# A change to a kernel

A Trainium2 kernel in raw Bass. Each change is traced through the code before it is run; then its result is given, and at the end why.

## The inputs

From the reference program:

~~~python
D_MODEL = 2048
BATCH = 1
SEQ = 256
DEPTH = 2
MIX_WIDTH = D_MODEL
HEAD_DIM = 128
ATTN_WIDTH = MIX_WIDTH // 2
N_HEADS = ATTN_WIDTH // HEAD_DIM
POOL_WIDTH = MIX_WIDTH - ATTN_WIDTH
POOL_WINDOWS = (2, 4, 8, 16)
N_POOL_GROUPS = len(POOL_WINDOWS)
POOL_GROUP = POOL_WIDTH // N_POOL_GROUPS
IN_WIDTH = 3 * ATTN_WIDTH + POOL_WIDTH
DILATED_CONFIGS = ((128, 1), (512, 4), (2048, 16))
Q_BLOCK = 64
ROPE_DIM = HEAD_DIM // 4
ROPE_THETA = 500000.0
D_FF = 4 * D_MODEL
EPS = 1e-6
NEG_BIG = -1e30
kernel_name = "hybrid_dilated_attn_multiscale_pool_encoder"
_drawn_inputs = setup_inputs
def setup_inputs(seed: int = 0) -> dict:
    key = jax.random.key(seed)
    ks = jax.random.split(key, 16)
    f32 = jnp.float32
    def gain(k, n):
        return 1.0 + 0.05 * jax.random.normal(k, (DEPTH, n), f32)
    x = jax.random.normal(ks[0], (BATCH, SEQ, D_MODEL), f32)
    positions = jnp.broadcast_to(jnp.arange(SEQ, dtype=jnp.int32), (BATCH, SEQ))
    return {
        "x": x,
        "positions": positions,
        "g_mix_pre": gain(ks[1], D_MODEL),
        "w_in": jax.random.normal(ks[2], (DEPTH, D_MODEL, IN_WIDTH), f32) * D_MODEL ** -0.5,
        "g_attn_out": gain(ks[3], ATTN_WIDTH),
        "w_pool": jax.random.normal(ks[4], (DEPTH, N_POOL_GROUPS, POOL_GROUP, POOL_GROUP), f32) * POOL_GROUP ** -0.5,
        "pool_scale": 1.0 + 0.1 * jax.random.normal(ks[5], (DEPTH, POOL_WIDTH), f32),
        "g_pool_out": gain(ks[6], POOL_WIDTH),
        "w_out": jax.random.normal(ks[7], (DEPTH, MIX_WIDTH, D_MODEL), f32) * MIX_WIDTH ** -0.5,
        "g_mix_post": gain(ks[8], D_MODEL),
        "g_ffn_pre": gain(ks[9], D_MODEL),
        "w_up": jax.random.normal(ks[10], (DEPTH, D_MODEL, D_FF), f32) * D_MODEL ** -0.5,
        "w_down": jax.random.normal(ks[11], (DEPTH, D_FF, D_MODEL), f32) * D_FF ** -0.5,
        "g_ffn_post": gain(ks[12], D_MODEL),
    }
def setup_inputs(seed=0):
    import zlib
    import numpy as np
    out = dict(_drawn_inputs(seed))
    spreads = {}
    factors = {}
    for name, (base, spread) in spreads.items():
        noise = np.random.default_rng([zlib.crc32(name.encode()), seed]).standard_normal(out[name].shape)
        drawn = base * np.exp(spread * noise) if base else spread * noise
        out[name] = __import__('jax').numpy.asarray(drawn.astype(out[name].dtype))
    for name, factor in factors.items():
        out[name] = (out[name] * factor).astype(out[name].dtype)
    return out
~~~

## The kernel

This version passes the check below. Parts that the changes do not touch are left out, as marked.

~~~python
import numpy as np
import concourse.bass as bass
from concourse import mybir
F32 = mybir.dt.float32
F32R = mybir.dt.float32r
I32 = mybir.dt.int32
ALU = mybir.AluOpType
ACT = mybir.ActivationFunctionType
AX = mybir.AxisListType
P = 128
D = 2048
SEQ = 256
DEPTH = 2
T = SEQ // P
# ... lines 15 to 17 left out
GROUP = HALF_W // len(WINDOWS)
D_FF = 4 * D
ROPE = 32
# ... lines 21 to 23 left out
CH = 512
KT = D // P
PAIRS = 4
FF_GROUPS = D_FF // D
UNITS_A = 8
CHUNKS = D // CH
HU_B1 = 2 * UNITS_A
HU_B2 = HU_B1 + CHUNKS
HU_F = HU_B2 + CHUNKS
HU_GROUP = 4 * CHUNKS
HU_LAYER = HU_F + FF_GROUPS * HU_GROUP
ACC_B1 = UNITS_A
ACC_B2 = ACC_B1 + CHUNKS
ACC_F = ACC_B2 + CHUNKS
ACC_LAYER = ACC_F + FF_GROUPS * 2 * CHUNKS
TB_Y = 4
# ... lines 40 to 46 stand in the diff
XG_LAYER = 24
SQ_Y = 8
SQ_B2 = 10
SQ_H2 = 18
SQ_F = 26
SQ_LAYER = 34
RS_X1, RS_P, RS_A, RS_POST1, RS_X2, RS_POST2 = 0, 2, 3, 4, 6, 8
RS_LAYER = 10
COL_X1, COL_P, COL_A, COL_POST1, COL_X2, COL_POST2 = 0, 2, 4, 6, 8, 10
# ... lines 56 to 61 left out
BAND = P + max(WINDOWS) // 2
BAND_AT = SEQ - BAND
RING = 2 * PAIRS
RAW = PAIRS
# ... lines 66 to 70 left out
def build(nc, x_in, positions, g_mix_pre, w_in, g_attn_out, w_pool, pool_scale, g_pool_out,
          w_out, g_mix_post, g_ffn_pre, w_up, w_down, g_ffn_post, out):
    top = [((nc.sbuf_base + 31) // 32) * 32]
    def region(nbytes):
        at = top[0]
# ... lines 76 to 78 left out
    def at(name, shape, dtype, offset):
        return nc.alloc_sbuf_tensor_at(name, shape, dtype, offset=offset)
    def own(name, shape, dtype=F32):
        return at(name, shape, dtype, region(4 * int(np.prod(shape[1:]))))
    x = own("x", [P, T, D])
    raw = own("raw", [P, RAW, 2 * CH])
    w_hi = own("w_hi", [P, RING, 2 * CH], F32R)
    w_lo = own("w_lo", [P, RING, 2 * CH], F32R)
    r_h = region(2 * 4 * KT * SEQ)
    h_hi = at("h_hi", [P, KT, SEQ], F32R, r_h)
    h_lo = at("h_lo", [P, KT, SEQ], F32R, r_h + 4 * KT * SEQ)
    qk_t = at("qk_t", [P, 2, 2 * SEQ], F32, r_h)
    probs = at("probs", [P, 2, T, SEQ], F32, r_h + 4096)
    probs_t = at("probs_t", [P, 2, T, SEQ], F32, r_h + 8192)
    o_sq = at("o_sq", [P, 2 * SEQ], F32, r_h + 12288)
    o_sqsum = at("o_sqsum", [P, 2 * SEQ], F32, r_h + 14336)
    r_f = region(2 * 4 * KT * SEQ)
    f_hi = at("f_hi", [P, KT, SEQ], F32R, r_f)
    f_lo = at("f_lo", [P, KT, SEQ], F32R, r_f + 4 * KT * SEQ)
    w_pool_s = at("w_pool_s", [P, len(WINDOWS) * 2, GROUP], F32, r_f)
    scale_row = at("scale_row", [P, HALF_W], F32, r_f + 4 * KT * SEQ)
    r_acc = region(4 * T * D)
    acc = at("acc", [P, T, D], F32, r_acc)
    pooled_t = at("pooled_t", [P, 2 * len(WINDOWS), SEQ], F32, r_acc)
    tmp_i = at("tmp_i", [P, T, SEQ], I32, r_acc)
    tmp = [at(f"tmp{n}", [P, T, SEQ], F32, r_acc + 2048 * (n + 1)) for n in range(3)]
    r_qkv = region(4 * 6 * T * CH)
    assert r_qkv == r_acc + 4 * T * D
    proj = at("proj", [P, UNITS_A, T, CH], F32, r_acc + 4 * D)
    y = at("y", [P, 2, T, CH], F32, r_acc + 4 * D)
# ... lines 109 to 114 stand in the diff
    rope_tmp = at("rope_tmp", [P, 4, 4, 4, ROPE // 2], F32, r_xg)
    ident = own("ident", [P, P])
    bias = own("bias", [P, T, SEQ])
    band = own("band", [P, len(WINDOWS), T, BAND])
    rows_mix = at("rows_mix", [2 * KT, P], F32, r_f)
    rows_others = at("rows_others", [4 * KT, P], F32, r_f + 4 * P)
    gains_d = own("gains_d", [P, 2, DEPTH + 1, KT])
    gains_half = own("gains_half", [P, 2, DEPTH + 1, KT // 2])
    gain = own("gain", [P, G_LAYER])
# ... lines 124 to 130 left out
    rstd = own("rstd", [P, 12])
# ... lines 132 to 141 left out
    acc_bank = [nc.alloc_psum_tensor(f"acc_bank{t}", [P, CH], F32) for t in range(T)]
    t_bank = [nc.alloc_psum_tensor(f"t_bank{n}", [P, CH], F32) for n in range(2)]
    s_bank = [nc.alloc_psum_tensor(f"s_bank{n}", [P, CH], F32) for n in range(2)]
    o_bank = nc.alloc_psum_tensor("o_bank", [P, CH], F32)
    ssa_bank = nc.alloc_psum_tensor("ssa_bank", [P, CH], F32)
    sem = nc.alloc_semaphore
    gains_loaded, others_loaded, pos_loaded = (sem("gains_loaded"), sem("others_loaded"),
                                               sem("pos_loaded"))
    ones_made, warm_done = sem("ones_made"), sem("warm_done")
    x_loaded = [sem(f"x_loaded{n}") for n in range(3)]
    raw_loaded = [sem(f"raw_loaded{p}") for p in range(RAW)]
    pool_w_loaded, scale_loaded = sem("pool_w_loaded"), sem("scale_loaded")
    post_row_loaded = sem("post_row_loaded")
    stored = sem("stored")
    hi_made, lo_made, w_used = sem("hi_made"), sem("lo_made"), sem("w_used")
    acc_done = sem("acc_done")
    acc_free = [sem(f"acc_free{t}") for t in range(T)]
    tb_done = [sem(f"tb_done{n}") for n in range(2)]
    tb_free = [sem(f"tb_free{n}") for n in range(2)]
    x_ready, xg_ready = sem("x_ready"), sem("xg_ready")
    st_hi, st_lo = sem("st_hi"), sem("st_lo")
# ... lines 163 to 168 stand in the diff
                                                      sem("band_ready"), sem("bias_ready"))
    angle_ready, rope_table_ready = sem("angle_ready"), sem("rope_table_ready")
    pooled_done, pooled_ready, y_done, y_ready = (sem("pooled_done"), sem("pooled_ready"),
                                                  sem("y_done"), sem("y_ready"))
    rope_step = sem("rope_step")
    s_done, score_ready, max_ready = sem("s_done"), sem("score_ready"), sem("max_ready")
    exp_done, rden_ready, prob_ready = sem("exp_done"), sem("rden_ready"), sem("prob_ready")
    o_done, o_squared, o_summed = sem("o_done"), sem("o_squared"), sem("o_summed")
    ssa_done = sem("ssa_done")
    def h_cols(t):
        return slice(t * P, (t + 1) * P)
# ... lines 180 to 187 stand in the diff
        else:
            eng.wait_ge(w_used, RING + PAIRS * hu + PAIRS)
    with nc.Block() as block:
        @block.sync
        def _(sp):
            sp.dma_start(rows_mix[:, :], g_mix_pre.rearrange("l (k p) -> (l k) p", p=P)
                         ).then_inc(gains_loaded, 16)
            x_rows = x_in[0].rearrange("(t p) d -> t p d", p=P)
            sp.dma_start(x[:, 0, 0:D // 2], x_rows[0][:, 0:D // 2]).then_inc(x_loaded[0], 16)
            def load_half(w, l, row, col, hu):
                for p in range(PAIRS):
                    sp.wait_ge(lo_made, hu * PAIRS + p + 1)
                    src = w[ld(l, 1), ld(row + p * 2 * P, 2 * P), ld(col, CH)]
# ... lines 201 to 203 left out
            def load_unit(w, l, row, col, hu):
                load_half(w, l, row, col, hu)
                load_half(w, l, row + HALF_W, col, hu + 1)
            def load_post_row(g, l):
                src = g[ld(l, 1), :].to_broadcast([P, D])
                sp.dma_start(post_row[:, :], src).then_inc(post_row_loaded, 16)
            def load_group(l, g):
                hu = l * HU_LAYER + HU_F + g * HU_GROUP
                with sp.Fori(0, CHUNKS) as u:
                    load_unit(w_up, l, 0, g * D + u * CH, hu + u * 2)
                with sp.Fori(0, CHUNKS) as c:
                    load_unit(w_down, l, g * D, c * CH, hu + 2 * CHUNKS + c * 2)
            with sp.Fori(0, DEPTH) as l:
                hu = l * HU_LAYER
                with sp.Fori(0, 2) as u:
                    load_unit(w_in, l, 0, 3 * HALF_W + u * CH, hu + u * 2)
                sp.wait_ge(acc_done, l * ACC_LAYER + 1)
                sp.dma_start(w_pool_s[:, :, :],
                             w_pool[ld(l, 1)].rearrange("a g (c p) d -> p (a g c) d", p=P)
                             ).then_inc(pool_w_loaded, 16)
                sp.dma_start(scale_row[:, :], pool_scale[ld(l, 1), :].to_broadcast([P, HALF_W])
                             ).then_inc(scale_loaded, 16)
                with sp.Fori(0, 6) as u:
                    load_unit(w_in, l, 0, u * CH, hu + 4 + u * 2)
                sp.wait_ge(post_ready, T_INIT + l * 4 * CHUNKS)
                load_post_row(g_mix_post, l)
                with sp.Fori(0, CHUNKS) as c:
                    load_half(w_out, l, HALF_W, c * CH, hu + HU_B1 + c)
                with sp.Fori(0, CHUNKS) as c:
                    load_half(w_out, l, 0, c * CH, hu + HU_B2 + c)
                with sp.Fori(0, FF_GROUPS - 1) as g:
                    load_group(l, g)
                sp.wait_ge(post_ready, T_INIT + l * 4 * CHUNKS + 2 * CHUNKS)
                load_post_row(g_ffn_post, l)
                load_group(l, FF_GROUPS - 1)
            out_rows = out[0].rearrange("(t p) d -> t p d", p=P)
            for t in range(T):
                for c in range(CHUNKS):
                    sp.wait_ge(x_ready, 16 * DEPTH + t * CHUNKS + c + 1)
                    sp.dma_start(out_rows[t][:, c_cols(c)], x[:, t, c_cols(c)]).then_inc(stored, 16)
# ... lines 244 to 254 stand in the diff
                    kt = k0 + 2 * p + k
                    xh, xl = hi[:, kt, h_cols(t)], lo[:, kt, h_cols(t)]
                    wh = w_hi[:, slot, c_cols(k)]
                    wl = w_lo[:, slot, c_cols(k)]
                    pe.matmul(bank[:, :], xh, wh, start=begin and k == 0, stop=False)
                    pe.matmul(bank[:, :], xh, wl, start=False, stop=False)
                    mm = pe.matmul(bank[:, :], xl, wh, start=False, stop=end and k == 1)
                if t == 1:
# ... lines 263 to 276 stand in the diff
                    pe.wait_ge(x_ready, l * 16 + 8 * h + i + 1)
                    if i >= 2:
                        pe.wait_ge(xg_ready, l * XG_LAYER + (0, XG_H2)[h] + i - 1)
                    for j in range(4):
                        tr = pe.transpose(t_bank[i % 2][:, h_cols(j)],
                                          x[:, t, c * CH + j * P:c * CH + (j + 1) * P],
                                          ident[:, :])
                    tr.then_inc(tb_done[i % 2], 1)
            def h_first_unit(l, h):
                def before(n, p):
                    if (n, p) == (1, 1):
                        h_turns(l, h, (4, 5))
                    if (n, p) == (2, 1):
                        h_turns(l, h, (6, 7))
                    if p % 2 == 0:
                        pe.wait_ge(st_lo, XG_SLOTS + l * XG_LAYER + (0, XG_H2)[h]
                                   + 2 * n + p // 2 + 1)
                return before
            pe.sem_inc(w_used, RING)
            for n in range(2):
                pe.sem_inc(acc_free[n], 1)
            pe.wait_ge(ident_made, 2)
            pe.wait_ge(gains_loaded, 16)
            pe.transpose(s_bank[0][:, 0:2 * KT], rows_mix[:, :], ident[0:2 * KT, 0:2 * KT]
# ... lines 301 to 303 left out
            pe.transpose(s_bank[1][:, 0:4 * KT], rows_others[:, :], ident[0:4 * KT, 0:4 * KT]
                         ).then_inc(gains_turned, 1)
            h_turns(0, 0, (2, 3))
            with pe.Fori(0, DEPTH) as l:
                hu0 = l * HU_LAYER
                a0 = l * ACC_LAYER
# ... lines 310 to 313 left out
                def pooled(g):
                    if g >= 2:
                        pe.wait_ge(pooled_ready, l * 4 + g - 1)
                    for ct in range(2):
                        ch = g * GROUP + ct * P
                        src = [proj[:, ch // CH, t, ch % CH:ch % CH + P] for t in range(T)]
                        dst = s_bank[g % 2]
# ... lines 321 to 325 left out
                        mm = pe.matmul(dst[:, o + BAND:o + SEQ], src[1],
                                       band[:, g, 1, BAND - BAND_AT:BAND], start=True, stop=True)
                    mm.then_inc(pooled_done, 1)
                def pool_out(g):
# ... lines 330 to 334 left out
                    for t in range(T):
                        for ct in range(2):
                            mm = pe.matmul(s_bank[g % 2][:, t * GROUP:(t + 1) * GROUP],
                                           pooled_t[:, 2 * g + ct, h_cols(t)],
                                           w_pool_s[:, 2 * g + ct, :], start=ct == 0, stop=ct == 1)
                    mm.then_inc(y_done, 1)
                def y_turn(i):
# ... lines 342 to 348 left out
                    tr.then_inc(tb_done[i % 2], 1)
                def turn_qk(c):
                    if c == 0:
                        pe.wait_ge(rope_step, l * 12 + 12)
                    for e in range(2):
# ... lines 354 to 363 left out
                        tr.then_inc(tb_done[e], 1)
                def scores(c):
                    for e in range(2):
# ... lines 367 to 371 left out
                        for t in range(T):
                            mm = pe.matmul(s_bank[e][:, t * SEQ:(t + 1) * SEQ],
                                           qk_t[:, e, h_cols(t)], qk_t[:, e, SEQ:2 * SEQ],
                                           start=True, stop=True)
                        mm.then_inc(s_done, 1)
                def turn_probs(c):
                    for e in range(2):
# ... lines 379 to 385 left out
                        tr.then_inc(tb_done[e], 1)
                def mix_values(c):
                    if c == 0:
                        for t in range(T):
                            pe.wait_ge(acc_free[t], a0 + 8 + 1)
# ... lines 391 to 393 left out
                    for e in range(2):
                        h = 2 * c + e
                        pe.wait_ge(tb_free[e], l * 8 + 2 * c + 2)
                        for kt in range(T):
                            mm = pe.matmul(o_bank[:, e * SEQ:(e + 1) * SEQ],
                                           proj[:, 6 + h // 4, kt, h_cols(h % 4)],
                                           probs_t[:, e, kt, :], start=kt == 0, stop=kt == 1)
                    mm.then_inc(o_done, 1)
                def with_v0(n, p):
                    if (n, p) == (0, 2):
                        for t in range(T):
                            pe.wait_ge(acc_free[t], a0 + 2 + 1)
# ... lines 406 to 445 left out
                for c0 in range(0, CHUNKS, 2):
                    for t in range(T):
                        for c in (c0, c0 + 1):
                            for p in range(PAIRS):
# ... lines 450 to 453 left out
                                pair(t, p, hu0 + HU_B2 + c, c % 2, f_hi, f_lo, 0,
                                     (acc_bank, s_bank)[c % 2][t], True, True,
                                     a0 + ACC_B2 + c - min(c, 1))
                                if (c, t, p) == (0, 0, 0):
                                    pe.wait_ge(o_summed, l * 4 + 4)
                                    for tt in range(T):
                                        for e in range(2):
                                            o = e * SEQ + tt * P
                                            mm = pe.matmul(ssa_bank[:, tt:tt + 1],
                                                           o_sqsum[:, o:o + P], ones[:, :],
                                                           start=e == 0, stop=e == 1)
                                    mm.then_inc(ssa_done, 1)
                                if (c, t, p) == (2, 1, 2):
# ... lines 467 to 506 stand in the diff
                        unit(hu + HU_GROUP - 2, r + 2 * CHUNKS - 1, f_hi, f_lo, down_last)
                group(0, True, False)
                with pe.Fori(1, FF_GROUPS - 1) as g:
                    group(g, False, False)
                group(FF_GROUPS - 1, False, True)
        @block.scalar
        def _(act):
            def split_hi(hu, half, which=range(PAIRS)):
                for p in which:
                    act.wait_ge(raw_loaded[p], hu * 16 + 16)
                    act.wait_ge(w_used, hu * PAIRS + p + 1)
                    act.copy(w_hi[:, half * PAIRS + p, :], raw[:, p, :]).then_inc(hi_made, 1)
            def stationary_hi(i, dst, slot, k):
                act.wait_ge(xg_ready, i + 1)
                act.copy(dst, xg[:, slot, :].rearrange("p (k n) -> p k n", k=k)).then_inc(st_hi, 1)
            def h_chunks(l, h, which):
                for i in which:
                    t, c = i // CHUNKS, i % CHUNKS
                    stationary_hi(l * XG_LAYER + (0, XG_H2)[h] + i,
                                  h_hi[:, 4 * c:4 * c + 4, h_cols(t)], i % 2, 4)
            def h_squares(l, h, t):
                for c in range(CHUNKS):
# ... lines 529 to 532 left out
                    act.activation(junk[:, :], x[:, t, c_cols(c)], ACT.Square,
                                   accum_out=ss_x[:, t, c:c + 1]).then_inc(sq_done, 1)
            def h_first_unit(l, h, hu):
                split_hi(hu + 1, 1, (1, 2, 3))
                h_squares(l, h, 0)
                h_chunks(l, h, range(4, 8))
                h_squares(l, h, 1)
            def take_proj(l, u, t):
                act.wait_ge(rstd_ready, T + l * RS_LAYER + RS_X1 + t + 1)
                result_stands(act, t, l * ACC_LAYER + u, l * HU_LAYER + u * 2 + 1)
                act.mul(proj_out(u, t), acc_bank[t][:, :], rstd[:, COL_X1 + t:COL_X1 + t + 1]
                        ).then_inc(acc_free[t], 1)
# ... lines 545 to 549 left out
            act.copy(warm[:, :], ones[:, :]).then_inc(warm_done, 1)
# ... lines 551 to 568 left out
            with act.Fori(0, DEPTH) as l:
                hu0 = l * HU_LAYER
                a0 = l * ACC_LAYER
# ... lines 572 to 608 left out
                def take_qk(c):
                    for e in range(2):
                        act.wait_ge(tb_done[e], l * TB_LAYER + TB_QK + 2 * c + 1)
                        act.copy(qk_t[:, e, :], t_bank[e][:, :]).then_inc(tb_free[e], 1)
# ... lines 613 to 627 left out
                def take_probs_t(c):
                    for e in range(2):
                        act.wait_ge(tb_done[e], l * TB_LAYER + TB_QK + 2 * c + 2)
# ... lines 631 to 633 left out
                def take_mix(t, c):
                    act.wait_ge(rstd_ready, T + l * RS_LAYER + RS_P + 1)
                    result_stands(act, t, a0 + ACC_B1 + c, hu0 + HU_B1 + c)
                    act.mul(acc[:, t, c_cols(c)], acc_bank[t][:, :],
                            rstd[:, COL_P + t:COL_P + t + 1]).then_inc(acc_free[t], 1)
                for c in range(CHUNKS):
# ... lines 640 to 644 left out
                    act.activation(o_sq[:, :], o_bank[:, :], ACT.Square).then_inc(o_squared, 1)
# ... lines 646 to 649 left out
                    stationary_hi(xg0 + XG_O + c, f_hi[:, 2 * c:2 * c + 2, :], c % 2, 2)
                    split_hi(hu + 1, 1 - c % 2, (1, 2, 3))
# ... lines 652 to 654 left out
                    split_hi(hu + 2, c % 2, (0,))
                take_mix(1, CHUNKS - 1)
                split_hi(hu0 + HU_B2 + 1, 1, (1, 2, 3))
                def post_square(base, n, result, t, c):
                    act.wait_ge(acc_free[t], 1 + result + 1)
                    act.wait_ge(sq_done, l * SQ_LAYER + base + n)
                    act.activation(junk[:, :], acc[:, t, ld(c * CH, CH)], ACT.Square,
                                   accum_out=ss_post[:, t, ld(c, 1)]).then_inc(sq_done, 1)
                def mix_square(t, c):
                    post_square(SQ_B2, mix_order(t, c), a0 + ACC_B2 + c, t, c)
                mix_square(0, 0)
                mix_square(0, 1)
                split_hi(hu0 + HU_B2 + 2, 0)
                mix_square(1, 0)
                split_hi(hu0 + HU_B2 + 3, 1)
                mix_square(1, 1)
                hu_f = hu0 + HU_F
                mix_square(0, 2)
                mix_square(0, 3)
                split_hi(hu_f, 0)
                h_chunks(l, 1, (0, 1))
                mix_square(1, 2)
# ... lines 677 to 709 stand in the diff
                            split_hi(hu + 8 + c * 2 + 2, 0)
                            split_hi(hu + 8 + c * 2 + 3, 1)
                        return
                    r = a0 + ACC_F + g * 8 + CHUNKS
                    with act.Fori(0, CHUNKS - 1) as c:
                        post_square(SQ_F, c * 2, r + c, 0, c)
                        split_hi(hu + 8 + c * 2 + 2, 0)
                        split_hi(hu + 8 + c * 2 + 3, 1)
                        post_square(SQ_F, c * 2 + 1, r + c, 1, c)
                    c = CHUNKS - 1
                    post_square(SQ_F, 2 * c, r + c, 0, c)
                    with act.If(l < DEPTH - 1):
                        split_hi(hu + HU_GROUP, 0)
                        h_chunks(l + 1, 0, (0, 1))
                        h_chunks(l + 1, 0, (2, 3))
                        split_hi(hu + HU_GROUP + 1, 1, (0,))
# ... lines 726 to 728 left out
                with act.Fori(1, FF_GROUPS - 1) as g:
                    group(g, False, False)
                group(FF_GROUPS - 1, False, True)
        @block.vector
        def _(dve):
            def split_lo(hu, half, which=range(PAIRS)):
                for p in which:
                    dve.wait_ge(hi_made, hu * PAIRS + p + 1)
                    slot = half * PAIRS + p
                    dve.tensor_tensor(w_lo[:, slot, :], raw[:, p, :],
                                      w_hi[:, slot, :].bitcast(F32), ALU.subtract
                                      ).then_inc(lo_made, 1)
            def scaled(i, slot, bank, g, k):
                dve.wait_ge(st_lo, i + 1)
                dve.tensor_tensor(
                    xg[:, slot, :].rearrange("p (k n) -> p k n", k=k),
                    bank[:, :].rearrange("p (k n) -> p k n", k=k),
                    gain[:, g:g + k, None].to_broadcast([P, k, CH // k]), ALU.mult
                    ).then_inc(xg_ready, 1)
            def mean(col, src):
                dve.tensor_scalar(src, src, 1.0 / D, EPS, ALU.mult, ALU.add,
                                  accum_out=mean_sq[:, col:col + 1]).then_inc(mean_ready, 1)
            def add_posts(l, h, which):
                for i in which:
                    t, c = i // CHUNKS, i % CHUNKS
                    col = (COL_POST2, COL_POST1)[h] + t
                    dve.wait_ge(rstd_ready, l * RS_LAYER + h * (RS_POST1 + T) + t + 1)
                    dve.wait_ge(post_ready, l * 4 * CHUNKS + h * (2 * CHUNKS)
                                + (ff_order, mix_order)[h](t, c) + 1)
                    dve.scalar_tensor_tensor(x[:, t, c_cols(c)], acc[:, t, c_cols(c)],
                                             rstd[:, col:col + 1], x[:, t, c_cols(c)],
                                             ALU.mult, ALU.add).then_inc(x_ready, 1)
            def h_chunks(l, h, which):
                for i in which:
                    dve.wait_ge(tb_done[i % 2], l * TB_LAYER + (0, TB_H2)[h] + i // 2 + 1)
                    scaled(l * XG_LAYER + (0, XG_H2)[h] + i, i % 2, t_bank[i % 2],
                           (G_MIX, G_FFN)[h] + 4 * (i % CHUNKS), 4)
            def mean_x(l, h, t):
                dve.wait_ge(sq_done, l * SQ_LAYER + (0, SQ_H2)[h] + 4 + 4 * t)
                mean((COL_X1, COL_X2)[h] + t, ss_x[:, t, :])
            def h_first_unit(l, h, hu):
                add_posts(l, h, (4, 5))
                split_lo(hu + 1, 1, (2, 3))
                mean_x(l, h, 0)
                h_chunks(l, h, (4, 5))
# ... lines 774 to 780 stand in the diff
            dve.memset(gains_d[:, :, DEPTH, :], 0.0).then_inc(setup_done, 1)
            dve.memset(gains_half[:, :, DEPTH, :], 0.0).then_inc(setup_done, 1)
            dve.wait_ge(gains_turned, 1)
            dve.tensor_copy(gain[:, G_MIX:G_MIX + KT], s_bank[0][:, 0:KT]).then_inc(gain_ready, 1)
            dve.tensor_copy(gains_d[:, 0, 0:DEPTH, :],
                            s_bank[0][:, 0:2 * KT].rearrange("p (l k) -> p l k", l=DEPTH)
                            ).then_inc(gains_ready, 1)
            dve.wait_ge(x_loaded[0], 16)
            dve.sem_inc(x_ready, 2)
            dve.wait_ge(gain_ready, 1)
            h_chunks(0, 0, (0, 1))
            split_lo(0, 0, (0, 1))
            dve.wait_ge(x_loaded[1], 16)
            dve.sem_inc(x_ready, 2)
            h_chunks(0, 0, (2, 3))
            split_lo(0, 0, (2, 3))
            dve.wait_ge(gains_turned, 2)
            half = KT // 2
            for at_col, n, src in ((G_FFN, KT, 0), (G_ATTN, half, 2 * KT), (G_POOL, half, 3 * KT)):
                dve.tensor_copy(gain[:, at_col:at_col + n], s_bank[1][:, src:src + n]
                                ).then_inc(gain_ready, 1)
            dve.tensor_copy(gains_d[:, 1, 0:DEPTH, :],
                            s_bank[1][:, 0:2 * KT].rearrange("p (l k) -> p l k", l=DEPTH)
                            ).then_inc(gains_ready, 1)
            for n in range(2):
                src = s_bank[1][:, (2 + n) * KT:(3 + n) * KT]
# ... lines 807 to 813 left out
            with dve.Fori(0, DEPTH) as l:
                hu0 = l * HU_LAYER
                a0 = l * ACC_LAYER
# ... lines 817 to 827 left out
                for t in range(T):
                    dve.wait_ge(acc_free[t], 1 + a0 + 6)
# ... lines 830 to 836 left out
                    for n, (a, b) in enumerate(((x1, cs), (x2, sn), (x2, cs), (x1, sn))):
                        dve.tensor_tensor(rope_tmp[:, n], a, b, ALU.mult).then_inc(rope_step, 1)
# ... lines 839 to 860 left out
                for i in range(4):
                    t, c = Y_ORDER[i]
                    dve.wait_ge(tb_done[i % 2], l * TB_LAYER + TB_Y + i // 2 + 1)
# ... lines 864 to 866 left out
                dve.tensor_scalar(mean_sq[:, COL_P:COL_P + 2], ss_p[:, :], 1.0 / HALF_W, EPS,
                                  ALU.mult, ALU.add).then_inc(mean_ready, 1)
                def masked_scores(c):
                    for e in range(2):
                        h = 2 * c + e
                        dve.wait_ge(s_done, l * HEADS + h + 1)
                        if c > 0:
                            dve.wait_ge(tb_done[e], l * TB_LAYER + TB_QK + 2 * c)
                        dve.scalar_tensor_tensor(
                            probs[:, e].rearrange("p t n -> p (t n)"), s_bank[e][:, :],
                            float(P) ** -0.5, bias[:, :, :].rearrange("p t n -> p (t n)"),
                            ALU.mult, ALU.add).then_inc(score_ready, 1)
# ... lines 879 to 881 left out
                def normalised(c):
                    for e in range(2):
# ... lines 884 to 889 left out
                        dve.tensor_scalar(probs[:, e, 1, :], probs[:, e, 1, :], rden[:, h, 1:2],
                                          None, ALU.mult).then_inc(prob_ready, 1)
# ... lines 892 to 913 left out
                def mixed(t, c):
                    result_stands(dve, t, a0 + ACC_B2 + c, hu0 + HU_B2 + c)
                    dve.scalar_tensor_tensor(acc[:, t, c_cols(c)],
                                             (acc_bank, s_bank)[c % 2][t][:, :],
                                             rstd[:, COL_A + t:COL_A + t + 1],
                                             acc[:, t, c_cols(c)], ALU.mult, ALU.add
                                             ).then_inc(acc_free[t], 1)
                def mean_post(base, n, col, t):
                    dve.wait_ge(sq_done, l * SQ_LAYER + base + n + 1)
                    mean(col + t, ss_post[:, t, :])
                dve.wait_ge(ssa_done, l + 1)
                dve.tensor_scalar(mean_sq[:, COL_A:COL_A + 2], ssa_bank[:, 0:2],
                                  1.0 / HALF_W, EPS, ALU.mult, ALU.add).then_inc(mean_ready, 1)
                dve.wait_ge(rstd_ready, T + l * RS_LAYER + RS_A + 1)
                mixed(0, 0)
                mixed(0, 1)
                split_lo(hu0 + HU_B2 + 2, 0)
                mixed(1, 0)
                split_lo(hu0 + HU_B2 + 3, 1)
                mixed(1, 1)
                hu_f = hu0 + HU_F
                mixed(0, 2)
                mixed(0, 3)
                mean_post(SQ_B2, mix_order(0, 3), COL_POST1, 0)
                add_posts(l, 1, range(4))
                h_chunks(l, 1, (0, 1))
                split_lo(hu_f, 0, (0, 1, 2))
                mixed(1, 2)
                h_chunks(l, 1, (2, 3))
                split_lo(hu_f, 0, (3,))
                mixed(1, 3)
# ... lines 945 to 956 stand in the diff
                    dst = acc[:, t, ld(c * CH, CH)]
                    if first:
                        dve.tensor_copy(dst, acc_bank[t][:, :]).then_inc(acc_free[t], 1)
                    else:
                        dve.tensor_tensor(dst, acc_bank[t][:, :], dst, ALU.add
# ... lines 962 to 979 stand in the diff
                        split_lo(hu + 8 + c * 2 + 3, 1)
                        down_sum(g, c, 1, first)
                    if not last:
                        return
                    c = CHUNKS - 1
                    for src, at_col in ((gains_d, G_MIX), (gains_half, G_ATTN)):
                        n = 2 * src.shape[3]
                        dve.tensor_copy(gain[:, at_col:at_col + n],
                                        src[:, :, ld(l + 1, 1), :].rearrange("p y a k -> p (y a) k")
                                        ).then_inc(gain_ready, 1)
                    down_sum(g, c, 0, first)
                    mean_post(SQ_F, ff_order(0, c), COL_POST2, 0)
                    add_posts(l + 1, 0, range(4))
                    with dve.If(l < DEPTH - 1):
                        dve.wait_ge(gain_ready, 4 + 2 * l + 2)
                        h_chunks(l + 1, 0, (0, 1))
                        split_lo(hu + HU_GROUP, 0, (0, 1, 2))
                        h_chunks(l + 1, 0, (2, 3))
                        split_lo(hu + HU_GROUP, 0, (3,))
                    down_sum(g, c, 1, first)
                    with dve.If(l < DEPTH - 1):
                        split_lo(hu + HU_GROUP + 1, 1, (0,))
                    mean_post(SQ_F, ff_order(1, c), COL_POST2, 1)
                    with dve.If(l < DEPTH - 1):
                        split_lo(hu + HU_GROUP + 1, 1, (1,))
                group(0, True, False)
                with dve.Fori(1, FF_GROUPS - 1) as g:
# ... lines 1007 to 1010 left out
        def _(pool):
            def stationary_lo(i, hi, lo, slot, k):
                pool.wait_ge(st_hi, i + 1)
                pool.tensor_tensor(lo, xg[:, slot, :].rearrange("p (k n) -> p k n", k=k),
                                   hi.bitcast(F32), ALU.subtract).then_inc(st_lo, 1)
# ... lines 1016 to 1021 left out
            def h_first_unit(l, h):
                root(l, (RS_X1, RS_X2)[h], (COL_X1, COL_X2)[h])
                h_chunks(l, h, range(4, 8))
                root(l, (RS_X1, RS_X2)[h] + 1, (COL_X1, COL_X2)[h] + 1)
            def root(l, rs, col, n=1):
                pool.wait_ge(mean_ready, l * RS_LAYER + rs + 1)
                pool.tensor_tensor(rstd[:, col:col + n], mean_sq[:, col:col + n],
                                   minus_half[:, 0:n], ALU.pow).then_inc(rstd_ready, 1)
# ... lines 1030 to 1035 left out
            pool.sem_inc(st_lo, XG_SLOTS)
            pool.sem_inc(rstd_ready, T)
            pool.sem_inc(post_ready, T_INIT)
            pool.memset(ident[:, :], 0.0).then_inc(ident_made, 1)
# ... lines 1040 to 1049 left out
            def rope_tables():
                ang, theta_c, r, turns, p1, p2 = (a[:, :, :] for a in rt)
                q = rt_i[:, :, :]
                half = ROPE // 2
# ... lines 1054 to 1098 left out
            def bias_table():
# ... lines 1100 to 1120 left out
                pool.sem_inc(bias_ready, 1)
            def band_table():
# ... lines 1123 to 1143 left out
                pool.sem_inc(band_ready, 1)
# ... lines 1145 to 1197 left out
~~~

## The check

Each version is built for the chip and then run in the instruction-level simulator with its race detector on. The run must end, and the outputs must be finite and agree with the reference within bounds. A version can fail by a data race, a semaphore race, a deadlock, NaN or inf, wrong values, a read of memory that it has not written, or a refusal by the build. The simulator fills memory that was never written with NaN and refuses most reads of bytes that still belong to an earlier tile.

## Change 1, to the kernel above

~~~diff
--- before.py
+++ after.py
@@ -40,7 +40,7 @@
 TB_QK = 6
 TB_H2 = 14
 TB_F = 18
-TB_LAYER = TB_F + FF_GROUPS * CHUNKS
+TB_LAYER = TB_F + 1
 XG_Y = 8
 XG_O = 12
 XG_H2 = 16
@@ -109,6 +109,7 @@
     junk = at("junk", [P, CH], F32, r_qkv + 4 * T * CH)
     junk_y = at("junk_y", [P, 2, CH], F32, r_acc)
     act_f = at("act_f", [P, T, CH], F32, r_qkv)
+    rstd_row = at("rstd_row", [P, SEQ], F32, r_qkv + 4 * (T + 1) * CH + 4 * T * CH)
     post_row = own("post_row", [P, D])
     r_xg = region(4 * XG_SLOTS * CH)
     xg = at("xg", [P, XG_SLOTS, CH], F32, r_xg)
@@ -163,6 +164,8 @@
     sq_done, mean_ready, rstd_ready = sem("sq_done"), sem("mean_ready"), sem("rstd_ready")
     post_ready = sem("post_ready")
     f_ready, fhi_made, flo_made = sem("f_ready"), sem("fhi_made"), sem("flo_made")
+    row_done, row_ready = sem("row_done"), sem("row_ready")
+    squared = sem("squared")
     setup_done, gains_turned, gains_ready, gain_ready = (sem("setup_done"), sem("gains_turned"),
                                                          sem("gains_ready"), sem("gain_ready"))
     ident_made, table_step, band_ready, bias_ready = (sem("ident_made"), sem("table_step"),
@@ -180,8 +183,12 @@
     def c_cols(c):
         return slice(c * CH, (c + 1) * CH)
     ld = bass.ds
-    def f_out(dst, u, t):
-        return dst[:, ld(u * 4, 4), h_cols(t)]
+    def f_turned(dst, t):
+        return dst[:, 0:4, h_cols(t)]
+    def f_part(dst, u, b):
+        return dst[:, 4 * u + 2 * b:4 * u + 2 * b + 2, :]
+    def up_bank(u, b):
+        return (acc_bank, s_bank)[u % 2][b]
     def result_stands(eng, t, result, hu):
         if t == 0:
             eng.wait_ge(acc_done, result + 1)
@@ -244,11 +251,11 @@
             sp.wait_ge(stored, 16 * T * CHUNKS)
         @block.tensor
         def _(pe):
-            def pair(t, p, hu, half, hi, lo, k0, bank, first, last, result):
+            def pair(t, p, hu, half, hi, lo, k0, bank, first, last, result, spare=0):
                 slot = half * PAIRS + p
                 begin, end = first and p == 0, last and p == PAIRS - 1
                 if begin:
-                    pe.wait_ge(acc_free[t], result + 1)
+                    pe.wait_ge(acc_free[t], result + 1 - spare)
                 if t == 0:
                     pe.wait_ge(lo_made, hu * PAIRS + p + 1 + RAW)
                 for k in range(2):
@@ -263,14 +270,14 @@
                     mm.then_inc(w_used, 1)
                 elif end:
                     mm.then_inc(acc_done, 1)
-            def unit(hu, result, hi, lo, before=None):
+            def unit(hu, result, hi, lo, before=None, spare=0):
                 for n in range(4):
                     t, half = n // 2, n % 2
                     for p in range(PAIRS):
                         if before is not None:
                             before(n, p)
                         pair(t, p, hu + half, half, hi, lo, 8 * half, acc_bank[t],
-                             half == 0, half == 1, result)
+                             half == 0, half == 1, result, spare)
             def h_turns(l, h, which):
                 for i in which:
                     t, c = i // CHUNKS, i % CHUNKS
@@ -467,40 +474,68 @@
                                     h_turns(l, 1, (0, 1))
                                 if (c, t, p) == (3, 1, 0):
                                     h_turns(l, 1, (2, 3))
-                def turn_f(g, u, t):
-                    pe.wait_ge(f_ready, l * 32 + g * 8 + u * 2 + t + 1)
-                    pe.wait_ge(flo_made, l * 32 + g * 8 + u * 2 + t + 1)
+                def turn_first(t):
+                    pe.wait_ge(f_ready, l * T + t + 1)
                     for j in range(4):
                         tr = pe.transpose(t_bank[t][:, h_cols(j)], act_f[:, t, h_cols(j)],
                                           ident[:, :])
                     tr.then_inc(tb_done[t], 1)
+                def spread_rstd():
+                    pe.wait_ge(rstd_ready, T + l * RS_LAYER + RS_X2 + T)
+                    for t in range(T):
+                        mm = pe.matmul(o_bank[:, h_cols(t)],
+                                       rstd[:, COL_X2 + t:COL_X2 + t + 1].to_broadcast([P, P]),
+                                       ident[:, :], start=True, stop=True)
+                    mm.then_inc(row_done, 1)
+                def up_unit(hu, u, result, before=None):
+                    for s in range(2 * PAIRS):
+                        half, p = s // PAIRS, s % PAIRS
+                        if before is not None:
+                            before(s)
+                        pe.wait_ge(lo_made, (hu + half) * PAIRS + p + 1 + RAW)
+                        for n in range(4):
+                            b = n // 2
+                            dst = up_bank(u, b)[:, (n % 2) * SEQ:(n % 2 + 1) * SEQ]
+                            if s == 0 and n % 2 == 0:
+                                pe.wait_ge(acc_free[b], result + (1 if u == 0 else 0))
+                            for k in range(2):
+                                kt = 2 * s + k
+                                col = k * CH + n * P
+                                wh = w_hi[:, s, col:col + P]
+                                wl = w_lo[:, s, col:col + P]
+                                begin = s == 0 and k == 0 and n % 2 == 0
+                                end = s == 2 * PAIRS - 1 and k == 1 and n % 2 == 1
+                                pe.matmul(dst, wh, h_hi[:, kt, :], start=begin, stop=False)
+                                pe.matmul(dst, wh, h_lo[:, kt, :], start=False, stop=False)
+                                mm = pe.matmul(dst, wl, h_hi[:, kt, :], start=False, stop=end)
+                            if s == 2 * PAIRS - 1 and n == 1:
+                                mm.then_inc(acc_done, 1)
+                        mm.then_inc(w_used, 1)
                 def group(g, first, last):
                     hu = hu0 + HU_F + g * HU_GROUP
                     r = a0 + ACC_F + g * (2 * CHUNKS)
-                    h_before = h_first_unit(l, 1) if first else None
-                    def up_first(n, p):
-                        if h_before is not None:
+                    if first:
+                        h_before = h_first_unit(l, 1)
+                        def up_first(n, p):
                             h_before(n, p)
-                        if (n, p) == (3, 2):
-                            turn_f(g, 0, 0)
-                    unit(hu, r, h_hi, h_lo, up_first)
-                    with pe.Fori(1, CHUNKS) as u:
-                        def up_next(n, p):
-                            if (n, p) == (1, 2):
-                                turn_f(g, u - 1, 1)
+                            if (n, p) == (3, 1):
+                                spread_rstd()
                             if (n, p) == (3, 2):
-                                turn_f(g, u, 0)
-                        unit(hu + u * 2, r + u, h_hi, h_lo, up_next)
+                                turn_first(0)
+                        unit(hu, r, h_hi, h_lo, up_first)
+                    for u in range(1 if first else 0, CHUNKS):
+                        def up_next(s):
+                            if first and u == 1 and s == 1:
+                                turn_first(1)
+                        up_unit(hu + u * 2, u, r + u, up_next)
                     def down_first(n, p):
-                        if (n, p) == (1, 2):
-                            turn_f(g, CHUNKS - 1, 1)
-                        if p == 0:
-                            pe.wait_ge(flo_made, T + l * 32 + g * 8 + (3, 7, 4, 8)[n])
+                        if n < 2:
+                            pe.wait_ge(flo_made, l * 32 + g * 8 + max(2, 4 * n + p + 1))
                     def down_last(n, p):
                         if (n, p) in ((2, 3), (3, 1)):
                             with pe.If(l < DEPTH - 1):
                                 h_turns(l + 1, 0, (0, 1) if n == 2 else (2, 3))
-                    unit(hu + 2 * CHUNKS, r + CHUNKS, f_hi, f_lo, down_first)
+                    unit(hu + 2 * CHUNKS, r + CHUNKS, f_hi, f_lo, down_first, 1)
                     with pe.Fori(1, CHUNKS - 1 if last else CHUNKS) as c:
                         unit(hu + 2 * CHUNKS + c * 2, r + CHUNKS + c, f_hi, f_lo)
                     if last:
@@ -677,33 +712,45 @@
                 h_chunks(l, 1, (2, 3))
                 split_hi(hu_f + 1, 1, (0,))
                 mix_square(1, 3)
-                def activate(g, u, t):
+                def activate_first(t):
                     act.wait_ge(rstd_ready, T + l * RS_LAYER + RS_X2 + t + 1)
-                    result_stands(act, t, a0 + ACC_F + g * 8 + u,
-                                  hu0 + HU_F + g * HU_GROUP + u * 2 + 1)
+                    result_stands(act, t, a0 + ACC_F, hu0 + HU_F + 1)
                     act.activation(act_f[:, t, :], acc_bank[t][:, :], ACT.Relu,
                                    scale=rstd[:, COL_X2 + t:COL_X2 + t + 1]
                                    ).then_inc(acc_free[t], 1)
-                    act.wait_ge(acc_free[t], 1 + a0 + ACC_F + g * 8 + u + 1)
+                    act.wait_ge(acc_free[t], 1 + a0 + ACC_F + 1)
                     act.activation(act_f[:, t, :], act_f[:, t, :], ACT.Square
                                    ).then_inc(f_ready, 1)
-                def f_chunk_hi(g, u, t):
-                    act.wait_ge(tb_done[t], l * TB_LAYER + TB_F + g * 4 + u + 1)
-                    act.copy(f_out(f_hi, u, t), t_bank[t][:, :].rearrange("p (k n) -> p k n", k=4)
+                def turned_hi(t):
+                    act.wait_ge(tb_done[t], l * TB_LAYER + TB_F + 1)
+                    act.copy(f_turned(f_hi, t), t_bank[t][:, :].rearrange("p (k n) -> p k n", k=4)
                              ).then_inc(fhi_made, 1)
+                def up_first(hu):
+                    activate_first(0)
+                    split_hi(hu + 2, 0)
+                    turned_hi(0)
+                    split_hi(hu + 3, 1, (0, 1, 2))
+                    activate_first(1)
+                    split_hi(hu + 3, 1, (3,))
+                    turned_hi(1)
                 def up_unit(g, u, hu):
-                    activate(g, u, 0)
                     split_hi(hu + 2, 0)
-                    f_chunk_hi(g, u, 0)
-                    split_hi(hu + 3, 1, (0, 1, 2))
-                    activate(g, u, 1)
-                    split_hi(hu + 3, 1, (3,))
-                    f_chunk_hi(g, u, 1)
+                    split_hi(hu + 3, 1)
+                    i = l * 2 * (FF_GROUPS * CHUNKS - 1) + 2 * (g * CHUNKS + u - 1)
+                    for b in range(2):
+                        act.wait_ge(acc_free[b], 1 + a0 + ACC_F + g * 8 + u + 1)
+                        act.activation(act_f[:, b, :], act_f[:, b, :], ACT.Square
+                                       ).then_inc(squared, 1)
+                        act.wait_ge(squared, i + b + 1)
+                        act.copy(f_part(f_hi, u, b),
+                                 act_f[:, b, :].rearrange("p (k n) -> p k n", k=2)
+                                 ).then_inc(fhi_made, 1)
                 def group(g, first, last):
                     hu = hu0 + HU_F + g * HU_GROUP
                     if first:
                         h_first_unit(l, 1, hu)
-                    with act.Fori(0, CHUNKS) as u:
+                        up_first(hu)
+                    for u in range(1 if first else 0, CHUNKS):
                         up_unit(g, u, hu + u * 2)
                     if not last:
                         with act.Fori(0, CHUNKS) as c:
@@ -774,7 +821,6 @@
                 add_posts(l, h, (6, 7))
                 h_chunks(l, h, (6, 7))
             dve.sem_inc(lo_made, RAW)
-            dve.sem_inc(flo_made, T)
             dve.memset(ones[:, :], 1.0).then_inc(ones_made, 1)
             dve.memset(rstd[:, :], 1.0).then_inc(setup_done, 1)
             dve.memset(acc[:, 1, :], 0.0).then_inc(setup_done, 1)
@@ -945,12 +991,31 @@
                 split_lo(hu_f + 1, 1, (0,))
                 mean_post(SQ_B2, mix_order(1, 3), COL_POST1, 1)
                 split_lo(hu_f + 1, 1, (1,))
-                def f_chunk_lo(g, u, t):
-                    dve.wait_ge(fhi_made, l * 32 + g * 8 + u * 2 + t + 1)
-                    dve.tensor_tensor(f_out(f_lo, u, t),
+                def turned_lo(t):
+                    dve.wait_ge(fhi_made, l * 32 + t + 1)
+                    dve.tensor_tensor(f_turned(f_lo, t),
                                       t_bank[t][:, :].rearrange("p (k n) -> p k n", k=4),
-                                      f_out(f_hi, u, t).bitcast(F32), ALU.subtract
+                                      f_turned(f_hi, t).bitcast(F32), ALU.subtract
                                       ).then_inc(flo_made, 1)
+                def take_row():
+                    dve.wait_ge(row_done, l + 1)
+                    dve.tensor_copy(rstd_row[:, :], o_bank[:, 0:SEQ]).then_inc(row_ready, 1)
+                def take_up(g, u):
+                    for b in range(2):
+                        result_stands(dve, b, a0 + ACC_F + g * 8 + u,
+                                      hu0 + HU_F + g * HU_GROUP + u * 2 + 1)
+                        dve.scalar_tensor_tensor(
+                            act_f[:, b, :].rearrange("p (k n) -> p k n", k=2),
+                            up_bank(u, b)[:, :].rearrange("p (k n) -> p k n", k=2), 0.0,
+                            rstd_row[:, None, :].to_broadcast([P, 2, SEQ]), ALU.max, ALU.mult
+                            ).then_inc(acc_free[b], 1)
+                def up_lo(g, u):
+                    for b in range(2):
+                        dve.wait_ge(fhi_made, l * 32 + g * 8 + u * 2 + b + 1)
+                        dve.tensor_tensor(f_part(f_lo, u, b),
+                                          act_f[:, b, :].rearrange("p (k n) -> p k n", k=2),
+                                          f_part(f_hi, u, b).bitcast(F32), ALU.subtract
+                                          ).then_inc(flo_made, 1)
                 def down_sum(g, c, t, first):
                     result_stands(dve, t, a0 + ACC_F + g * 8 + CHUNKS + c,
                                   hu0 + HU_F + g * HU_GROUP + 2 * CHUNKS + c * 2 + 1)
@@ -962,18 +1027,21 @@
                                           ).then_inc(acc_free[t], 1)
                 def group(g, first, last):
                     hu = hu0 + HU_F + g * HU_GROUP
-                    def up_unit(u, at_start):
-                        split_lo(hu + u * 2 + 2, 0)
-                        if at_start:
-                            mean_x(l, 1, 1)
-                        f_chunk_lo(g, u, 0)
-                        split_lo(hu + u * 2 + 3, 1)
-                        f_chunk_lo(g, u, 1)
                     if first:
                         h_first_unit(l, 1, hu)
-                        up_unit(0, True)
-                    with dve.Fori(1 if first else 0, CHUNKS) as u:
-                        up_unit(u, False)
+                        split_lo(hu + 2, 0)
+                        mean_x(l, 1, 1)
+                        turned_lo(0)
+                        take_row()
+                        split_lo(hu + 3, 1)
+                        turned_lo(1)
+                        dve.wait_ge(row_ready, l + 1)
+                    for u in range(1 if first else 0, CHUNKS):
+                        split_lo(hu + u * 2 + 2, 0)
+                        split_lo(hu + u * 2 + 3, 1, (0, 1, 2))
+                        take_up(g, u)
+                        split_lo(hu + u * 2 + 3, 1, (3,))
+                        up_lo(g, u)
                     with dve.Fori(0, CHUNKS - 1 if last else CHUNKS) as c:
                         down_sum(g, c, 0, first)
                         split_lo(hu + 8 + c * 2 + 2, 0)
~~~

### Trace

1. The hunks in order.
- `TB_LAYER` goes from 18+16 to 19.
- `rstd_row` is a 1024-byte view at r_qkv+10240.
- New semaphores are `row_done`, `row_ready` and `squared`.
- `f_out` becomes `f_turned` (kt 0..3), with `f_part` (kt 4u+2b, 2 wide) and `up_bank` (acc_bank for even u, s_bank for odd u).
- `pair` and `unit` gain `spare`.
- PE gets `turn_first`, `spread_rstd` (o_bank), `up_unit` (weights stationary, h moving) and new `flo_made` waits in `down_first`.
- ACT gets `activate_first`, `turned_hi` and an `up_unit` that squares act_f and copies to f_hi.
- DVE loses `sem_inc(flo_made, T)` and gains `turned_lo`, `take_row`, `take_up` and `up_lo`.

2. `TB_LAYER`. F turns were 16 per bank per layer. Now `turn_first` runs once per t_bank per layer. ACT waits for l*19+18+1. For l=0 that is 19, after 18 earlier increments. The next layer's first h turn is waited at 19+1=20. The count is exact.

3. Is `rstd_row` live over something? act_f covers r_qkv+0..4095, junk 4096..6143 and rstd_row 10240..11263. y ends at r_acc+16384 = r_qkv. proj starts at r_acc+8192, so rstd_row lies in proj slot 4, t=1. Its earlier readers finish before the FFN: PE reaches `spread_rstd` after them, and DVE waits `row_done`. The next write is the next layer's `take_proj`, behind results that PE starts only after `acc_free` counts every `take_up`. Other views may be declared in omitted lines; none printed overlaps.

4. Layout of `up_unit`. Slot s=4*half+p holds rows for kt=2s+k, the same mapping as `pair`. The output of stationary `w_hi[:, s, k*CH+n*P...]` is 128 features by 256 tokens, feature 512u+128n, hence kt 4u+n. With b=n//2, `f_part` gives 4u+2b+(n%2). For u=3, n=3 both give kt 15. `f_turned` puts unit 0 at kt 0..3, tokens by t. Shapes and mapping agree.

5. Two accumulation halves share a bank. Does the second lose its sum? `begin` holds only for s=0, k=0, n even. That matmul clears the whole bank's bits. Then n=1 issues with start=False, finds clear bits over columns 256..511, overwrites, and later adds. This is the Trainium skill's PSUM idiom: first_mm only on the first matmul in the bank, with disjoint columns. No later start comes in that bank within the unit. `stop` falls on the odd half's last matmul, and last_mm has no effect on data. Closed.

6. Bank reuse. `acc_free` starts at 1, so a value v means v-1 results taken. Group 0, with r the first result: u=1 waits r+1, so results below r are taken, including `mixed(1,3)` on s_bank. u=2 waits r+2, so result r has left acc_bank. u=3 waits r+3, so r+1 has left s_bank. The first down unit uses spare=1 and waits r+4, so r+2 has left acc_bank while DVE may still read r+3 in s_bank. Down c=1 waits r+6 and so covers s_bank. In a middle group u=0 waits result+1, all taken. The next layer's s_bank writes follow these PE waits. No bank conflict remains.

7. When does a result stand? For b=0, `acc_done` rides on the last n=1 matmul. For b=1, `w_used` >= RING+4*(hu+1)+4 needs the eighth increment, on n=3 of s=7. Matmuls complete in program order per the Trainium skill's TensorE page, so both hold. `w_used` still rises by 8 per unit and `acc_done` by 1.

8. `acc_free` is incremented by ACT for u=0 of group 0 and by DVE for u=1. Can the two increments pass each other? PE at u=1, s=1 runs `turn_first(1)`, waiting f_ready = 2l+2, which ACT gives after both its increments. The u=1 result appears only after that, so DVE's increment is later. All remaining FFN increments are DVE's, and ACT's waits take values DVE has reached. No semaphore race.

9. `spread_rstd` at (3,1): deadlock? It needs Pool's second root, hence `mean_x(l,1,1)`, which follows `split_lo(hu+2,0)`. That needs ACT `split_hi(hu+2,0)` with w_used >= 4(hu+2)+4, produced by n=2, p=3, already issued. ACT first does `activate_first(0)`, needing root 0 and PE's n=1 result. Pool first finishes chunks 4..7, whose turns PE issued by (2,1). No cycle. Then (3,2) turns act_f[0]; t_bank[0]'s old reader is covered by the (3,0) st_lo wait for chunk 6, t_bank[1]'s by the (3,2) wait for chunk 7. `turn_first(1)` needs ACT through `split_hi(hu+3,(0,1,2))`, available after unit 0. DVE `take_row` waits for a matmul issued before the turn it has already consumed.

10. Values of the row. `matmul` gives lhsT.T@rhs, with lhsT[k,m]=rstd[k] and rhs the identity, so out[m,n]=rstd[n]. Both operands are F32 with dim 0 stepping one partition; the zero step is in the free dim. The second start in o_bank clears bits, not the first half's data. The old readers of o_bank precede `o_summed` and the st_lo chain. DVE copies out and waits `row_ready` = l+1 before use. `take_up` computes max(x,0)*rstd, and squaring gives relu(rstd*x)^2 since a power -0.5 root is positive. It has one PSUM tensor input and one SBUF input: legal.

11. act_f lifetime. DVE writes it and increments `acc_free`; ACT waits for 1+result+1, squares in place, waits `squared`, then copies to f_hi. i is 0 for g=0,u=1 and 28 for g=3,u=3; layer 1 starts at 30, matching 15 units of 2. DVE `up_lo` waits `fhi_made`, so the next `take_up` follows ACT's last read. Before the first `take_up`, both `turned_lo` calls waited for `fhi_made`, which follows `tb_done`, so PE's transposes have read act_f.

12. f_hi/f_lo reuse. Group 1's first copy follows `take_up(1,0)`, which follows `acc_done` of a matmul issued after all group 0 down matmuls. Readers have completed.

13. `flo_made`: 2 + 30 = 32 per layer. Down n=0,p reads pair p and waits max(2,p+1); n=1 waits 5+p. For p=3, n=1 that is 8, the last pair. In group 0, kt 0..3 needs both turned token halves, hence 2. The removed T base belonged to the removed `T + l*32` wait; the new waits have no base. Are weights blocked behind this? DVE has split hu+8 and hu+9 before `up_lo(g,3)`, and ACT's splits need only u=3's `w_used`. No cycle.

14. Engine order for splits: group 0 DVE splits hu+2, hu+3, then hu+4 onward. ACT does the same, and SP is unchanged. `take_up(u)` waits on unit u, which needs the lo of hu+2u and hu+2u+1, done one round earlier.

15. No fault was found. The riskiest access is the interleaved two-half accumulation with alternating banks, closed by `begin = s == 0 and k == 0 and n % 2 == 0` and by `pe.wait_ge(acc_free[b], result + (1 if u == 0 else 0))`. Remaining doubt is an unseen view over `rstd_row` and builder acceptance of the broadcast stationary operand. The forecast is a pass.

Verdict before the run: it passes the check (chance of passing: 86 in 100).

### Result

The version passed the check. It also gave the right result on a Trainium2 chip.

## Why change 1 passed

A near version failed with a data race:

~~~text
PsumBankConflict: PSUM bank conflict (core 0): DVE READ(acc_bank1) and the earlier PE WRITE(acc_bank1) both use PSUM bank 1, partitions 0-31, and nothing orders them: the earlier instruction is PE instruction #2477 and engine DVE is only synchronized with PE instructions through #2440.
Prior Instruction I-3720 :  PE Matmult out=[dt.float32@acc_bank1_set:[[512, 128], [1, 256]]] in=[dt.float32r@h_hi_53_set+512:[[4096, 128], [1, 256]], dt.float32r@w_hi_51_set+1280:[[8192, 128], [1, 128]]] start_tensor_calc=False stop_tensor_calc=False tile_size=(128, 128) tile_position=(0, 0) 
[cut]
~~~

From that version to this one:

~~~diff
--- before.py
+++ after.py
@@ -493,11 +493,10 @@
                         if before is not None:
                             before(s)
-                        if s == 0:
-                            for b in range(2):
-                                pe.wait_ge(acc_free[b], result)
                         pe.wait_ge(lo_made, (hu + half) * PAIRS + p + 1 + RAW)
                         for n in range(4):
                             b = n // 2
                             dst = up_bank(u, b)[:, (n % 2) * SEQ:(n % 2 + 1) * SEQ]
+                            if s == 0 and n % 2 == 0:
+                                pe.wait_ge(acc_free[b], result + (1 if u == 0 else 0))
                             for k in range(2):
                                 kt = 2 * s + k
~~~

The easiest place to break is the first up unit of a middle or last group, which follows a down unit in the same `acc_bank`. `acc_free` starts at 1, so a value v means v-1 results taken. For u == 0 the line `pe.wait_ge(acc_free[b], result + (1 if u == 0 else 0))` waits until result-1, the last down chunk, has been read. For u > 0 the banks alternate, the last result in the same bank is result-2 or an earlier one, and waiting for `result` is enough.

The near version waited for `result` at every u. That leaves the t 1 `down_sum` of result-1 unordered with PE; the t 0 one comes before the `split_lo` of the next unit, for which PE waits on `lo_made`.

The message fits. Elements `h_hi`+512 mean kt 2, and `w_hi`+1280 = 1024+256 means s 1, k 0, n 2, hence b 1 and `acc_bank1` at an even u. PE #2440 to #2477 is 37 matmuls: 24 for s 0, 12 for n 0 and 1 of s 1, then this one. So #2440 is likely the down unit's last matmul, and the DVE read is likely the last `down_sum` with t 1; the cut message does not name it.

The rule is the Trainium skill's PSUM page: two engines on one bank and quadrant must be ordered. The message applies the same rule.

The trace in hindsight. The forecast was right. Step 6 decided it: "In a middle group u=0 waits result+1, all taken" is exactly the condition the near version lacked. Step 5 closed the other PSUM risk, one start per bank with the second half overwriting on clear bits. Step 3 rested partly on left-out lines, for other views over `rstd_row` and for readers of `proj`; step 10 did so for the earlier readers of `o_bank`. The result settles both doubts of step 15: no harmful overlap with `rstd_row` showed, and the broadcast stationary operand was accepted. The chip run, reported separately, also gave the right result.

To carry over. When a kernel starts alternating PSUM banks and relaxes the bank-free wait by one result, check each unit where the alternation begins or restarts. If the previous result sits in the same bank, that unit still needs the full wait.
